# A change to a kernel

A Trainium2 kernel in raw Bass. Each change is traced through the code before it is run; then its result is given, and at the end why.

## The inputs

From the reference program:

~~~python
D_MODEL = 1024
BATCH = 1
SEQ = 512
DEPTH = 2
POOL_WIDTH = D_MODEL // 4
FOURIER_WIDTH = D_MODEL // 4
ATTN_WIDTH = D_MODEL // 2
POOL_WINDOWS = (2, 4, 8, 16)
N_POOL_GROUPS = len(POOL_WINDOWS)
POOL_GROUP_DIM = POOL_WIDTH // N_POOL_GROUPS
N_FOURIER_GROUPS = 4
FOURIER_GROUP_DIM = FOURIER_WIDTH // N_FOURIER_GROUPS
ATTN_HEADS = 4
ATTN_HEAD_DIM = ATTN_WIDTH // (2 * ATTN_HEADS)
ATTN_V_DIM = 2 * ATTN_HEAD_DIM
Q_BLOCK = 128
D_FF = 2816
IN_COLS = POOL_WIDTH + FOURIER_WIDTH + 3 * ATTN_WIDTH
NORM_EPS = 1e-6
HEAD_DIM = 64
N_HEADS_MOBA = 6
N_HEADS_DIL = 6
N_HEADS_MEM = 4
D_MOBA = N_HEADS_MOBA * HEAD_DIM
D_DIL = N_HEADS_DIL * HEAD_DIM
D_MEM = N_HEADS_MEM * HEAD_DIM
D_MIX = D_MOBA + D_DIL + D_MEM
D_IN = 4 * D_MOBA + 4 * D_DIL + 2 * D_MEM
N_MEM = 256
MOBA_BLOCK = 256
MOBA_TOPK = 3
MOBA_Q_CHUNK = 32
DIL_PATTERNS = ((128, 1), (512, 4), (2048, 16))
ROPE_THETA = 10000.0
EPS = 1e-6
_drawn_inputs = setup_inputs
def setup_inputs(seed=0):
    out = dict(first_inputs(seed))
    for name, value in second_inputs(seed + 1).items():
        if name != "x":
            out[name + "_2"] = value
    return out
def setup_inputs(seed=0):
    import zlib
    import numpy as np
    out = dict(_drawn_inputs(seed))
    spreads = {}
    factors = {'mem_2': 2.718, 'norm_g_2': 8.0, 'mem_norm_g_2': 8.0, 'qk_g_2': 8.0}
    for name, (base, spread) in spreads.items():
        noise = np.random.default_rng([zlib.crc32(name.encode()), seed]).standard_normal(out[name].shape)
        drawn = base * np.exp(spread * noise) if base else spread * noise
        out[name] = __import__('jax').numpy.asarray(drawn.astype(out[name].dtype))
    for name, factor in factors.items():
        out[name] = (out[name] * factor).astype(out[name].dtype)
    return out
~~~

## The kernel

This version passes the check below. Parts that the changes do not touch are left out, as marked.

~~~python
from contextlib import ExitStack
import math
import numpy as np
import concourse.bass as bass
from concourse import mybir
F32 = mybir.dt.float32
F32R = mybir.dt.float32r
ALU = mybir.AluOpType
ACT = mybir.ActivationFunctionType
AX_X = mybir.AxisListType.X
P = 128
D = 1024
T = 512
KB = D // P
TB = T // P
LAYERS = 2
FF = 2816
FB = FF // P
PANEL = 2048
LO_PARTS = 4
EPS = 1e-6
MASKED = -1e30
# ... lines 23 to 29 left out
LAYER2_PANELS = 2 * GROUPS + OUT_PANELS
BASE2 = LAYERS * LAYER1_PANELS
ALL_PANELS = BASE2 + LAYERS * LAYER2_PANELS
# ... lines 33 to 38 stand in the diff
SLOPES = [2.0 ** (-8.0 * (i + 1) / HEADS1) for i in range(HEADS1)]
PAD = 8
WINDOWS = (2, 4, 8, 16)
TOE = 2 * T - P
G_FFN1, G_MIX, G_FFN2, G_POOL, G_HEAD, G_KEEP, G_LAM, NV1 = 0, 8, 16, 24, 26, 30, 31, 32
G_NORM, G_MEM, G_QK, NV2 = 0, 8, 16, 32
C_ID, C_MEAN, C_HALF, C_HEAD, C_EPS = range(5)
NC = 5 * P + 1
# ... lines 47 to 54 left out
    + [("pool", c, None) for c in range(2)]
    + [("four", c, 11 if c else None) for c in range(2)]
)
# ... lines 58 to 63 stand in the diff
NORMED_BEFORE = [sum(u[0] in NORMED for u in MIX_UNITS[:i]) for i in range(NU + 1)]
SPLIT_BEFORE = [sum(u[0] not in WHOLE for u in MIX_UNITS[:i]) for i in range(NU + 1)]
READY_BEFORE = [sum(u[3] is None for u in MIX_UNITS[:i]) for i in range(NU + 1)]
# ... lines 67 to 71 left out
class Stage:
    def __init__(self, l, gi, branch):
        self.l, self.gi, self.branch = l, gi, branch
        self.memory = branch is None
# ... lines 76 to 90 left out
    stage = here if i >= 0 else before
# ... lines 92 to 98 left out
    before = None
# ... lines 100 to 104 left out
        before = here
    for s in range(LAG_Y):
        step(None, before, s, tail)
def shape_constants():
    i = np.arange(P)
    consts = np.zeros((P, NC), np.float64)
# ... lines 111 to 117 left out
    causal = np.where(lag >= 0, 0.0, MASKED)
    count = ((lag <= 128).astype(int) + (lag % 4 == 0) + (lag % 16 == 0)) * (lag >= 0)
    dilated = np.where(count > 0, np.log(np.maximum(count, 1)), MASKED)
# ... lines 121 to 127 left out
    sign = np.where(i % 64 < 32, -1.0, 1.0)[:, None]
    rope = np.stack([np.cos(ang).T[i % 32], sign * np.sin(ang).T[i % 32]], 1)
    c64 = 2 * np.pi * np.outer(np.arange(64), np.arange(64)) / 64
    chan = np.zeros((P, 2, P))
    for g in range(2):
        s = slice(64 * g, 64 * g + 64)
        chan[s, 0, s] = np.cos(c64) / 8
        chan[s, 1, s] = np.sin(c64) / 8
    cs = 2 * np.pi * (np.outer(t, t) % T) / T
    seq = np.stack([np.cos(cs), -np.sin(cs)]) / math.sqrt(T)
    seq = seq.reshape(2, TB, P, T).transpose(0, 2, 1, 3).reshape(2, P, PANEL)
# ... lines 139 to 145 stand in the diff
def build(nc, x, mem, stream, vecs1, vecs2, final_g, lamv, consts, dist, masks, recip, rope, out):
    ctx = ExitStack()
    with ctx:
        def sb(name, shape, dt=F32, stack=ctx):
            return stack.enter_context(nc.sbuf_tensor(name, shape, dt))
        def sem(name):
            return ctx.enter_context(nc.semaphore(name))
        x_sb = sb("x_sb", [P, KB, T])
        h_hi = sb("h_hi", [P, KB, T], F32R)
        h_lo = sb("h_lo", [P, KB, T], F32R)
        raw = sb("raw", [P, 2, PANEL])
        w_hi = sb("w_hi", [P, 2, PANEL], F32R)
        w_lo = sb("w_lo", [P, 2, PANEL], F32R)
        cst = sb("cst", [P, NC])
        v1_all = sb("v1_all", [P, LAYERS * NV1])
        v2_all = sb("v2_all", [P, LAYERS * NV2])
        fin_g = sb("fin_g", [P, KB])
# ... lines 163 to 169 left out
        ms = sb("ms", [P, 2, T])
        guess = sb("guess", [P, 2, T])
        newt = sb("newt", [P, 2, T])
        hraw = sb("hraw", [P, 2, T])
        mx = sb("mx", [P, 2, 2])
        nmx = sb("nmx", [P, 2, 2])
# ... lines 176 to 179 left out
        eps = cst[:, NC - 1:NC]
# ... lines 181 to 186 left out
        first = ExitStack()
# ... lines 188 to 192 left out
        q_sb = sb("q_sb", [P, HEADS1, T], F32, mix)
# ... lines 194 to 201 left out
        bias = sb("bias", [P, 2, TOE], F32, mix)
        dist_sb = sb("dist_sb", [P, TOE], F32, mix)
        prob1 = sb("prob1", [P, 2, 2, T], F32, mix)
# ... lines 205 to 217 left out
        mask = sb("mask", [P, 2, T], F32, two)
# ... lines 219 to 228 left out
        xs = sb("xs", [P, 2, T], F32, two)
        qk = sb("qk", [P, 2, T], F32, two)
# ... lines 231 to 237 stand in the diff
        raw_ready = [sem("raw_ready0"), sem("raw_ready1")]
        hi_split = sem("hi_split")
# ... lines 240 to 267 left out
        bias_ready = sem("bias_ready")
        s_scores = sem("s_scores")
        s_max = sem("s_max")
        s_exp = sem("s_exp")
        s_att = sem("s_att")
        s_tr = sem("s_tr")
        s_thi = sem("s_thi")
# ... lines 275 to 280 stand in the diff
        mem_sum = sem("mem_sum")
        mem_guess = sem("mem_guess")
# ... lines 283 to 297 left out
        t_scores, t_max, t_exp, t_att, t_tr, t_thi = (
# ... lines 299 to 303 left out
        stored = sem("stored")
        block = ctx.enter_context(nc.Block())
# ... lines 306 to 313 stand in the diff
                    sp.dma_start(raw[:, bass.ds(s, 1), :],
                                 stream[bass.ds(2 * i + s, 1)].rearrange("a p n -> p a n")
                                 ).then_inc(raw_ready[s], 16)
            def turn(l, gi, j):
                rot = 12 * l + 2 * (gi - 2) + j
                sp.wait_ge(xs_ready, rot + 1)
                if rot:
                    sp.wait_ge(hn_rot, rot)
                for i in range(4):
                    o, n = 32 * i, 32 * (i ^ 1)
                    sp.dma_start(hraw[o:o + 32, 1, :], xs[n:n + 32, j, :]).then_inc(turned, 16)
            for p in range(BASE2 + 2, ALL_PANELS + SPARE_PANELS):
                sp.wait_ge(lo_split, LO_PARTS * (p - 1))
                sp.dma_start(raw[:, p % 2, :], stream[p]).then_inc(raw_ready[p % 2], 16)
                l, at = divmod(p - BASE2, LAYER2_PANELS)
# ... lines 329 to 331 left out
            for i in range(KB):
                sp.wait_ge(x_ready, 8 * (3 * LAYERS + LAYERS) + DONE_ORDER.index(i) + 1)
                sp.dma_start(out[:, i, :], x_sb[:, i, :]).then_inc(stored, 16)
            sp.wait_ge(stored, 16 * KB)
# ... lines 336 to 346 left out
        def _(pe):
# ... lines 348 to 428 left out
            def mixer1(l, n, p0):
# ... lines 430 to 491 left out
                def fill(s):
# ... lines 493 to 513 left out
                    elif s >= UNITS1:
                        if s == UNITS1:
                            panel(p0 + MIX_PANELS)
                            pe.wait_ge(s_max, u0 + UNITS1)
                            pe.wait_ge(unit_lo, lo0 + NU)
                        for k in range(s - UNITS1, KB - 1 if s == UNITS1 + 5 else s - UNITS1 + 1):
                            if k >= 4:
                                pe.wait_ge(s_y, HEADS1 * l + k - 3)
                            for g in range(2):
                                project(0, g, 1, k, k)
                        if s == UNITS1 + 5:
# ... lines 525 to 531 stand in the diff
                        finish(FILL_STEPS[s], mm)
                pe.wait_ge(unit_lo, lo0 + BEFORE1)
                u0 = UNITS1 * l
                for s in range(UNITS1 + 6):
                    if s < UNITS1:
                        h, b = units1[s]
                        if s >= 1:
                            pe.wait_ge(s_max, u0 + s)
                        for j in range(2):
                            r, c = slice(64 * j, 64 * j + 64), slice(P * b, P * b + P)
                            mm = pe.matmul(ps[:, j, :], q_sb[r, h, c], k_sb[r, h, :], start=True, stop=True)
                        mm.then_inc(s_scores, 1)
                    if 3 <= s <= UNITS1 + 2:
# ... lines 545 to 550 left out
                                              att1[:, u % 2, P * kb:P * kb + P], const(C_ID))
                        mm.then_inc(s_tr, 1)
                    if s >= 5 and (s - 5) % 2 == 1 and s - 5 < UNITS1:
# ... lines 554 to 560 stand in the diff
                            mm = pe.matmul(ps[:, 6 + h % 2, q], v_sb[:, kb, c], at_sb[:, kb, q],
                                           start=kb == 0, stop=kb == TB - 1)
                        mm.then_inc(s_o, 1)
# ... lines 564 to 570 stand in the diff
                                  start=False, stop=True).then_inc(s_osum, 1)
                    fill(s)
                project_out(p0 + MIX_PANELS, 1, lambda k: pe.wait_ge(s_y, HEADS1 * l + k - 3),
# ... lines 574 to 576 left out
            def mem_chunk(c, p, act_hi, act_lo, width):
# ... lines 578 to 610 left out
            def attention_step(here, before, s, produce):
                unit = lagged(here, before, s, 0)
                if unit:
# ... lines 614 to 618 left out
                    elif not stage.memory:
                        pe.wait_ge(t_exp if u == 0 and before.memory else t_max, stage.u0 + u)
# ... lines 621 to 631 left out
                if unit:
# ... lines 633 to 638 left out
                    for h in range(2):
                        for kb in range(stage.widths[u] // P):
                            if stage.memory:
                                n = 256 * h + P * kb
                                dst, src = ps[:, 2 + u % 2, n:n + P], att2[:, h, 256 * (u % 2) + P * kb:256 * (u % 2) + P * kb + P]
# ... lines 644 to 698 left out
            def stack2(l):
# ... lines 700 to 703 left out
                for c in range(4):
                    pe.wait_ge(x_ready, 8 * n + DONE_ORDER.index(c) + 1)
# ... lines 706 to 731 left out
                def tail(s):
# ... lines 733 to 735 left out
                    if s == 0:
                        panel(p0 + 2 * GROUPS)
                        pe.wait_ge(t_max, UNITS2 * (l + 1))
# ... lines 739 to 746 left out
                        for g in range(2):
                            project(1, g, 1, Y_ORDER[s - 2], s - 2)
# ... lines 749 to 758 stand in the diff
                mixer_p0 = p0 + FFN_PANELS
                mixer1(l, 3 * l + 1, mixer_p0)
# ... lines 761 to 764 left out
        def _(act):
            def split(p, s):
                act.wait_ge(raw_ready[s], 8 * (p - s) + 16)
                for half in range(2):
                    c = slice(PANEL // 2 * half, PANEL // 2 * (half + 1))
                    act.activation(w_hi[:, s, c], raw[:, s, c], ACT.Copy).then_inc(hi_split, 1)
# ... lines 771 to 784 stand in the diff
                w = slice(0, width)
                act.activation(guess[:, :, w], ms[:, :, w], ACT.Abs_reciprocal_sqrt)
                act.drain()
# ... lines 788 to 794 stand in the diff
                    act.activation(slot, x_sb[:, DONE_ORDER[i], :], ACT.Square).then_inc(square_ready, 1)
                def high(i):
                    m = DONE_ORDER[i]
                    act.activation(h_hi[:, m, :], x_sb[:, m, :], ACT.Copy,
                                   scale=gain[:, m:m + 1]).then_inc(h_hi_ready, 1)
                if h_used:
                    for i in range(KB - 2):
                        act.wait_ge(x_ready, 8 * n + i + 1)
                        square(i)
                    act.wait_ge(panel_done, last_panel + 1)
                for i in range(KB):
                    act.wait_ge(x_ready, 8 * n + i + 1)
# ... lines 807 to 812 stand in the diff
                    square(i)
                act.wait_ge(mean_ready, n + 1)
                guesses(ps[:, SUM_BANK, :], T, guess_ready)
            def gained2(n, gain, last_panel, h_used):
                def square(i):
                    act.activation(y[:, i, :], x_sb[:, DONE_ORDER[i], :], ACT.Square).then_inc(square_ready, 1)
                def high(i):
                    m = DONE_ORDER[i]
                    act.activation(h_hi[:, m, :], x_sb[:, m, :], ACT.Copy,
                                   scale=gain[:, m:m + 1]).then_inc(h_hi_ready, 1)
# ... lines 823 to 833 left out
            def feed_forward(F, p0, odd, before_two=False):
                def two_silu(i):
                    for e in range(2):
                        split_after(p0 + 2 * i + e, (odd + e) % 2)
                        act.wait_ge(gate_in, FB * F + 2 * i + e + 1)
                        act.activation(hraw[:, e, :], hraw[:, e, :], ACT.Silu).then_inc(silu_ready, 1)
                if F == 0:
                    two_silu(0)
                    act.wait_ge(in_two, 16)
                    act.activation(mem_sqs[:], mem_sb[:], ACT.Square).then_inc(mem_sq, 1)
# ... lines 844 to 849 left out
                    act.activation(newt[:, 1, 0:256], guess[:, 1, 0:256], ACT.Square).then_inc(mem_guess, 1)
# ... lines 851 to 853 left out
                for d in range(DOWN_PANELS - 1):
                    split_after(pd + d, (odd + d) % 2)
                    if before_two and d == 7:
                        load_memory()
                        act.dma_start(mask[:].rearrange("p a n -> p (a n)"), masks).then_inc(in_two, 16)
                        act.dma_start(rope_sb[:].rearrange("p a n -> p (a n)"), rope).then_inc(in_two, 16)
            def mixer1(l, p0):
                act.dma_start(dist_sb[:], dist).then_inc(in_mix, 16)
                act.dma_start(rec_sb[:].rearrange("p a n -> p (a n)"), recip).then_inc(in_mix, 16)
                def unit_high(i):
                    kind, c, bank, ends = MIX_UNITS[i]
# ... lines 865 to 870 left out
                    src, scale = hraw[:, i % 2, :] if kind in NORMED else ps[:, bank, :], 1.0
                    if kind == "a":
                        dst = apad[:, c, PAD:PAD + T]
                    elif kind in ("f", "yf"):
                        dst = f_hi[:, c, :]
                    elif kind == "fc":
                        dst = fc_hi[:, c, :]
                    elif kind == "four":
                        dst = h_hi[:, 2 + c, :]
                    else:
                        dst, scale = h_hi[:, c, :], gain1(l, G_POOL)[:, c:c + 1]
                    act.activation(dst, src, ACT.Copy, scale=scale).then_inc(unit_hi, 1)
                for i in range(BEFORE1):
                    kind, c, bank, ends = MIX_UNITS[i]
                    if (kind, c) == ("v", 0):
                        split_after(p0 + 7, 0)
                    if ends is not None and (kind, c) != ("a", 1):
                        split_after(p0 + ends, (ends + 1) % 2)
                    if kind not in WHOLE:
                        unit_high(i)
# ... lines 891 to 897 stand in the diff
                act.wait_ge(unit_lo, NU * l + BEFORE1)
                for s in range(UNITS1 + 7):
                    if s - 1 in FILL_STEPS:
                        unit_high(FILL_STEPS[s - 1])
                    if s >= 6 and (s - 6) % TB == TB - 1 and s - 6 < UNITS1:
                        h = (s - 6) // TB
                        act.wait_ge(s_o, 2 * (HEADS1 * l + h + 1))
                        act.activation(sq[:, 0, :], ps[:, 6 + h % 2, :], ACT.Square).then_inc(s_osq, 1)
# ... lines 906 to 916 stand in the diff
                            head_bias(s // TB + 1)
                    if 3 <= s <= UNITS1 + 2:
# ... lines 919 to 921 left out
                        if b % 2 == 0 and h:
                            act.wait_ge(s_o, 2 * (HEADS1 * l + h) - 1 + b // 2)
# ... lines 924 to 929 stand in the diff
                            split_after(p0 + ends, (ends + 1) % 2)
                    if s == 4:
# ... lines 932 to 934 left out
            def head_norm_in(j, bank, width, gain):
                w = slice(0, width)
                g = v2_all[:, bass.ds(gain, 1)]
                act.activation(xs[:, j, w], ps[:, bank, w], ACT.Copy, scale=g)
                act.activation(sq[:, j, w], ps[:, bank, w], ACT.Square).then_inc(hn_in, 1)
            def mean_square(i, j, bank, width):
                w = slice(0, width)
                act.wait_ge(hn_mm, i + 1)
                act.activation(ms[:, j, w], ps[:, bank, w], ACT.Identity, bias=eps).then_inc(hn_ms, 1)
            def query_out(l, gi):
                G = GROUPS * l + gi
                act.wait_ge(chunk_ready, 2 * G + 1)
                act.activation(sq[:, 0, :], ps[:, 6, :], ACT.Square).then_inc(hn_in, 1)
                act.wait_ge(hn_out, G)
                act.activation(xs[:, 0, :], ps[:, 6, :], ACT.Copy,
                               scale=v2_all[:, bass.ds(NV2 * l + G_QK + 2 * gi, 1)]).then_inc(xs_ready, 1)
            def key_out(l, gi):
                p = BASE2 + LAYER2_PANELS * l + 2 * gi
                act.wait_ge(panel_done, p + 1)
                act.activation(xs[:, 1, :], ps[:, 4, :], ACT.Copy,
                               scale=v2_all[:, bass.ds(NV2 * l + G_QK + 2 * gi + 1, 1)]).then_inc(xs_ready, 1)
                act.activation(sq[:, 1, :], ps[:, 4, :], ACT.Square).then_inc(hn_in, 1)
# ... lines 957 to 961 left out
            def attention_step(here, before, s, produce):
# ... lines 963 to 966 left out
                if unit:
# ... lines 968 to 972 left out
                    if stage.memory:
                        src = ps[:, 2 + u % 2, :].rearrange("p (h k n) -> p h k n", h=2, k=2)
                    else:
                        src = ps[:, 2:4, 0:P * kbs].rearrange("p h (k n) -> p h k n", k=kbs)
                    act.activation(pt[:, :, 0:kbs, P * b:P * b + P], src, ACT.Copy).then_inc(t_thi, 1)
                unit = lagged(here, before, s, LAG_ATT)
                if unit and not unit[0].memory:
# ... lines 980 to 983 left out
                    for h in range(2):
                        ins = act.activation(att2[:, h, w], prob2[:, h, w], ACT.Copy, scale=rsum[:, u % 2, h:h + 1])
                    ins.then_inc(t_att, 1)
                unit = lagged(here, before, s, 0)
                if unit:
                    stage, u = unit
                    act.wait_ge(t_max, stage.u0 + u + 1)
                    for h in range(2):
                        if stage.memory:
                            w, src = slice(256 * (u % 2), 256 * (u % 2) + 256), ps[:, h, 0:256]
# ... lines 994 to 1000 stand in the diff
                    key_out(here.l, here.gi + 1)
                if here and here.last and s == 0:
                    second_split(here.l, here.gi)
                if here and not here.memory and s == 4:
                    act.wait_ge(v_tr, 7 * here.l + here.gi)
                    for h in range(2):
                        c = slice(64 * h, 64 * h + 64)
                        ins = act.activation(vp[:, :, h, c], ps[:, 5, :].rearrange("p (t n) -> p t n", t=TB)[:, :, c],
                                             ACT.Copy)
                    ins.then_inc(v_thi, 1)
# ... lines 1011 to 1023 left out
            def stack2(l):
# ... lines 1025 to 1030 left out
                qk = NV2 * l + G_QK
# ... lines 1032 to 1038 left out
                act.activation(hraw[:, 1, 0:256], ps[:, 3, 0:256], ACT.Copy).then_inc(v_in, 1)
# ... lines 1040 to 1051 left out
                act.activation(y[:, 2:4 - l, :], att2[:, n, :], ACT.Square).then_inc(scale_guess, 1)
# ... lines 1053 to 1058 left out
                for h in range(2):
                    ins = act.activation(
                        vm[:, :, :, h, 64 * h:64 * h + 64],
                        ps[:, 4, :].rearrange("p (t c n) -> p t c n", t=2, c=2)[:, :, :, 64 * h:64 * h + 64], ACT.Copy)
                ins.then_inc(v_thi, 1)
                act.wait_ge(panel_done, p0 + 4)
                split(p0 + 5, 1)
                query_out(l, 2)
                run_stages(l, attention_step, producer)
                for j in range(OUT_PANELS - (l + 1 < LAYERS)):
# ... lines 1069 to 1086 stand in the diff
                feed_forward(2 * l, p0, 0)
                gained(3 * l + 1, gain1(l, G_MIX), p0 + FFN_PANELS - 1, 0)
                mixer1(l, p0 + FFN_PANELS)
                gained(3 * l + 2, gain1(l, G_FFN2), p2 - 1, 0, True)
                feed_forward(2 * l + 1, p2, 1, l + 1 == LAYERS)
                if l + 1 < LAYERS:
                    gained(3 * l + 3, gain1(l + 1, G_FFN1), p2 + FFN_PANELS - 1, 1)
            for l in range(LAYERS):
                stack2(l)
# ... lines 1096 to 1103 stand in the diff
                                         op0=ALU.subtract, op1=ALU.mult, reverse0=True)
                dve.drain()
            def remainder(dst, src, hi):
                return dve.tensor_tensor(dst, src, hi.bitcast(F32), ALU.subtract)
            def low(n, i, gain):
                m = DONE_ORDER[i]
                dve.wait_ge(h_hi_ready, 8 * n + i + 1)
                dve.scalar_tensor_tensor(out=h_lo[:, m, :], in0=x_sb[:, m, :], scalar=gain[:, m:m + 1],
                                         in1=h_hi[:, m, :].bitcast(F32), op0=ALU.mult,
                                         op1=ALU.subtract).then_inc(h_ready, 1)
            def add_squares(n):
# ... lines 1115 to 1121 left out
                dve.tensor_tensor(sq[:, 0, :], ps[:, 7, :], sq[:, 0, :], ALU.add).then_inc(square_sum, 1)
            def add_squares2(n, weighted):
                def add(out, i, acc, w):
# ... lines 1125 to 1128 left out
                for i, m in enumerate(DONE_ORDER):
# ... lines 1130 to 1134 left out
                    else:
# ... lines 1136 to 1138 left out
                        ins = add(y[:, 0, :] if last else ps[:, 6, :], i, ps[:, 6, :], None)
                    dve.drain()
                ins.then_inc(square_sum, 1)
            def update(done, scale, n=None, gain=None, lag=1):
                for i in range(KB + lag):
                    if i < KB:
                        m = DONE_ORDER[i]
                        dve.wait_ge(*done(i))
                        dve.scalar_tensor_tensor(out=x_sb[:, m, :], in0=ps[:, m, :], scalar=scale, in1=x_sb[:, m, :],
                                                 op0=ALU.mult, op1=ALU.add).then_inc(x_ready, 1)
# ... lines 1149 to 1152 left out
            def feed_forward(n, F, p0, o0, next_n, next_gain):
                dve.wait_ge(guess_ready, n + 1)
                newton(T)
                def two_gated(i):
                    for e in range(2):
                        dve.wait_ge(panel_done, p0 + 2 * i + e + 1)
                        c = bass.ds(2 * i + e, 1)
                        dve.tensor_tensor(hraw[:, e, :], ps[:, 2 * e, :], rstd, ALU.mult).then_inc(gate_in, 1)
                        dve.tensor_tensor(sq[:, e, :], ps[:, 2 * e + 1, :], rstd, ALU.mult).then_inc(gate_up_out, 1)
# ... lines 1162 to 1168 left out
                if n == 0:
# ... lines 1170 to 1175 left out
                    dve.tensor_tensor(mem_sqs[:, 0, 0:256], mem_sqs[:, 0, 0:256], mem_sqs[:, 0, 256:512],
                                      ALU.add).then_inc(mem_sq, 1)
# ... lines 1178 to 1201 left out
            def pool_block(l, c):
# ... lines 1203 to 1227 left out
                remainder(m_lo[:, c, :], hraw[:, c, :], m_hi[:, c, :]).then_inc(pooled, 1)
            def mixer1(l, n, p0):
# ... lines 1230 to 1235 left out
                def unit_done(i):
                    kind, c, bank, ends = MIX_UNITS[i]
# ... lines 1238 to 1241 left out
                def unit_whole(i):
                    kind, c, bank, ends = MIX_UNITS[i]
                    src = ps[:, bank, :]
                    unit_done(i)
                    if kind == "v":
# ... lines 1247 to 1253 stand in the diff
                    kind, c, bank, ends = MIX_UNITS[i]
                    src = ps[:, bank, :]
                    if kind in NORMED:
                        unit_done(i)
                        src = hraw[:, i % 2, :]
                        dve.scalar_tensor_tensor(out=src, in0=ps[:, bank, :], scalar=1.0, in1=rstd,
# ... lines 1260 to 1262 left out
                    if kind == "a":
                        ins = dve.memset(tick[:], 0.0)
                    elif kind in ("f", "yf"):
                        ins = remainder(f_lo[:, c, :], src, f_hi[:, c, :])
                    elif kind == "fc":
                        ins = remainder(fc_lo[:, c, :], src, fc_hi[:, c, :])
                    elif kind == "four":
                        ins = remainder(h_lo[:, 2 + c, :], src, h_hi[:, 2 + c, :])
                    else:
                        ins = dve.scalar_tensor_tensor(out=h_lo[:, c, :], in0=src,
                                                       scalar=v1_all[:, NV1 * l + G_POOL + c:NV1 * l + G_POOL + c + 1],
                                                       in1=h_hi[:, c, :].bitcast(F32), op0=ALU.mult, op1=ALU.subtract)
                    ins.then_inc(unit_lo, 1)
                for i in range(BEFORE1):
                    kind, c, bank, ends = MIX_UNITS[i]
# ... lines 1278 to 1287 left out
                u0 = UNITS1 * l
                for s in range(UNITS1 + 8):
                    if s < UNITS1:
                        h, b = units1[s]
                        dve.wait_ge(s_scores, u0 + s + 1)
                        if b == 0:
                            dve.wait_ge(bias_ready, HEADS1 * l + h + 1)
                        if s >= 2:
# ... lines 1296 to 1306 stand in the diff
                        if u >= 2:
                            dve.wait_ge(s_tr, u0 + u - 1)
                        h, b = units1[u]
                        first = ssum[:, u % 2, 0:1]
                        dve.reciprocal(rsum[:, u % 2, 1:2], ssum[:, u % 2, 1:2])
                        dve.tensor_scalar(dg[:, h, P * b:P * b + P], const(C_ID), first, first, ALU.mult, ALU.mult)
                        dve.drain()
                        dve.scalar_tensor_tensor(out=rsum[:, u % 2, 0:1], in0=rsum[:, u % 2, 1:2], scalar=nlam_all[:, l:l + 1],
                                                 in1=first, op0=ALU.mult, op1=ALU.mult)
                        dve.drain()
                        dve.scalar_tensor_tensor(out=att1[:, u % 2, :], in0=prob1[:, u % 2, 1, :],
                                                 scalar=rsum[:, u % 2, 0:1], in1=prob1[:, u % 2, 0, :],
# ... lines 1319 to 1330 stand in the diff
                        remainder(h_lo[:, 4 + h, :], hraw[:, 0, :], h_hi[:, 4 + h, :]).then_inc(s_y, 1)
                project_out(p0 + MIX_PANELS, 18 * l + KB - 1, n + 1, v1_all[:, NV1 * l + G_FFN2:NV1 * l + G_FFN2 + KB])
            def head_root(G, width):
                dve.wait_ge(hn_guess, G + 1)
                newton(width, 2)
            def head_norm(width, scales, dst):
                w = slice(0, width)
                for j in range(2):
                    ins = dve.scalar_tensor_tensor(out=dst[:, j, w], in0=xs[:, j, w], scalar=scales[j],
                                                   in1=guess[:, j, w], op0=ALU.mult, op1=ALU.mult)
                ins.then_inc(hn_out, 1)
            def attention_step(here, before, s, produce):
                unit = lagged(here, before, s, 0)
                if unit:
                    stage, u = unit
                    b, w = u % TB, slice(0, stage.widths[u])
# ... lines 1347 to 1360 stand in the diff
                        ins = dve.tensor_tensor(y[:, 6 + c, :], ps[:, 2 + c, :], scale2[:], ALU.mult)
                    ins.then_inc(gate_raw, 1)
                if here and s == 4 and not here.last:
# ... lines 1364 to 1370 stand in the diff
                    o = 256 * (u % 2) if stage.memory else 0
                    w = slice(o, o + stage.widths[u])
                    dve.wait_ge(t_exp, stage.u0 + u + 1)
                    if stage.memory and u >= 2:
                        dve.wait_ge(t_tr, stage.u0 + u - 1)
                    ins = dve.reciprocal(rsum[:, u % 2, :], ssum[:, u % 2, :])
                    if stage.memory:
                        dve.drain()
                        for h in range(2):
                            ins = dve.tensor_scalar(att2[:, h, w], prob2[:, h, w], rsum[:, u % 2, h:h + 1], None, ALU.mult)
                        ins.then_inc(t_att, 1)
                    else:
                        ins.then_inc(t_rsum, 1)
# ... lines 1384 to 1395 left out
            def head_ms(i, j, bank):
                dve.wait_ge(hn_mm, i + 1)
                dve.tensor_tensor(ms[:, j, :], ps[:, bank, :], eps2[:], ALU.add).then_inc(hn_ms, 1)
            def producer(l, gi):
# ... lines 1400 to 1402 left out
                def rotate(j):
# ... lines 1404 to 1407 left out
                    dve.tensor_tensor(xs[:, j, :], xs[:, j, :], hraw[:, 1, :], ALU.add).then_inc(hn_rot, 1)
                def step(s):
# ... lines 1410 to 1417 left out
                    if s == (4 if more else STEPS - 1):
                        dve.wait_ge(panel_done, p_gv + 1)
                        dve.tensor_tensor(hraw[:, 0, :], ps[:, 4, :], scale2[:], ALU.mult).then_inc(v_in, 1)
# ... lines 1421 to 1431 left out
            def stack2(l):
# ... lines 1433 to 1439 left out
                if l == 0:
                    dve.tensor_scalar(prob2[:, 1, :], ps[:, 6, :], EPS, None, ALU.add)
                    dve.drain()
                    dve.scalar_tensor_tensor(out=prob2[:, 0, :], in0=prob2[:, 1, :], scalar=EPS, in1=ps[:, 4, :],
                                             op0=ALU.mult, op1=ALU.add).then_inc(scale_in, 1)
                else:
                    dve.tensor_scalar(prob2[:, 0, :], ps[:, 6, :], EPS, None, ALU.add).then_inc(scale_in, 1)
# ... lines 1447 to 1477 left out
                if l + 1 < LAYERS:
                    dve.wait_ge(t_o, GROUPS * (l + 1))
                    memory_norm(l + 1)
                    dve.memset(vm[:], 0.0)
                    project_out(p0 + 2 * GROUPS, 18 * LAYERS + OUT_PANELS * l, n + 1,
# ... lines 1483 to 1489 stand in the diff
            dve.wait_ge(lam_exp, 1)
            e = hraw[:, 1, 8:12].rearrange("p (l n) -> p l n", l=LAYERS)
            dve.tensor_tensor(nlam_all[:], e[:, :, 1], e[:, :, 0], ALU.subtract)
            dve.drain()
            dve.tensor_tensor(nlam_all[:], nlam_all[:],
                              v1_all[:].rearrange("p (l n) -> p l n", l=LAYERS)[:, :, G_LAM], ALU.subtract)
            for l in range(LAYERS):
                heads = v1_all[:, NV1 * l + G_HEAD:NV1 * l + G_HEAD + HEADS1]
# ... lines 1498 to 1508 stand in the diff
                dve.drain()
                feed_forward(3 * l, 2 * l, p0, 18 * l, 3 * l + 1, v1_all[:, NV1 * l + G_MIX:NV1 * l + G_MIX + KB])
                mixer1(l, 3 * l + 1, p0 + FFN_PANELS)
                if l + 1 < LAYERS:
                    after = v1_all[:, NV1 * (l + 1) + G_FFN1:NV1 * (l + 1) + G_FFN1 + KB]
# ... lines 1514 to 1522 left out
def weight_stream(inp, const):
    out = np.zeros((ALL_PANELS + SPARE_PANELS, P, PANEL), np.float32)
    at = 0
# ... lines 1526 to 1530 left out
        both = np.stack([gate.reshape(D, FB, P), up.reshape(D, FB, P)], 2).reshape(D, 2 * FF)
# ... lines 1532 to 1555 left out
        for branch in range(2):
# ... lines 1557 to 1564 left out
def kernel(**inputs):
# ... lines 1566 to 1571 left out
    vecs1 = [np.concatenate([
# ... lines 1573 to 1575 left out
    vecs2 = [np.concatenate([
# ... lines 1577 to 1598 left out
~~~

## The check

Each version is built for the chip and then run in the instruction-level simulator with its race detector on. The run must end, and the outputs must be finite and agree with the reference within bounds. A version can fail by a data race, a semaphore race, a deadlock, NaN or inf, wrong values, a read of memory that it has not written, or a refusal by the build. The simulator fills memory that was never written with NaN and refuses most reads of bytes that still belong to an earlier tile.

## Change 1, to the kernel above

~~~diff
--- before.py
+++ after.py
@@ -33,6 +33,7 @@
 SPARE_PANELS = 2
 DOWN_ORDER = [4, 5, 6, 7, 0, 1, 2, 3]
 DONE_ORDER = [0, 1, 4, 6, 7, 5, 2, 3]
+X_PAIRS = [0, 4, 6, 2]
 SUM_BANK = 4
 HEADS1 = 4
 UNITS1 = HEADS1 * TB
@@ -58,6 +59,7 @@
 BEFORE1 = 20
 MIX_UNITS = [(kind, c, i % 4 if i < BEFORE1 else 2 + c, ends) for i, (kind, c, ends) in enumerate(MIX_ORDER)]
 FILL_STEPS = {5: 20, 7: 21, 8: 22, 9: 23, 10: 24, 11: 25}
+NORM_STEPS = {UNITS1 + 1: 0, UNITS1 + 2: 1, UNITS1 + 4: 2, UNITS1 + 7: 3}
 WHOLE = ("q", "k", "v")
 NORMED = ("a", "f")
 NU = len(MIX_UNITS)
@@ -139,7 +141,7 @@
     f = np.float32
     return {
         "consts": consts.astype(f), "dist": dist.astype(f),
-        "masks": np.stack([causal, dilated], 1).reshape(P, 2 * TOE).astype(f),
+        "masks": np.stack([-causal, -dilated], 1).reshape(P, 2 * TOE).astype(f),
         "recip": recip.reshape(P, 2 * T).astype(f), "rope": rope.reshape(P, 2 * T).astype(f),
         "chan": chan.reshape(P, 2 * P).astype(f), "seq": seq.astype(f),
     }
@@ -231,7 +233,8 @@
         prob2 = sb("prob2", [P, 2, T], F32, two)
         two.close()
         ps = ctx.enter_context(nc.psum_tensor("ps", [P, 8, 512], F32))
-        in_x = sem("in_x")
+        in_x = [sem(f"in_x{i}") for i in range(len(X_PAIRS))]
+        in_cst = sem("in_cst")
         in_small = sem("in_small")
         in_mix = sem("in_mix")
         in_two = sem("in_two")
@@ -275,6 +278,8 @@
         s_o = sem("s_o")
         s_osq = sem("s_osq")
         s_osum = sem("s_osum")
+        s_oms = sem("s_oms")
+        s_oraw = sem("s_oraw")
         s_oguess = sem("s_oguess")
         s_y = sem("s_y")
         mem_sq = sem("mem_sq")
@@ -306,8 +311,10 @@
         units1 = [(h, b) for h in range(HEADS1) for b in range(TB)]
         @block.sync
         def _(sp):
-            for s in range(2):
-                sp.dma_start(raw[:, s, :], stream[s]).then_inc(raw_ready[s], 16)
+            sp.dma_start(raw[:, 0, :], stream[0]).then_inc(raw_ready[0], 16)
+            for i, m in enumerate(X_PAIRS):
+                sp.dma_start(x_sb[:, m:m + 2, :], x.rearrange("p (k n) -> p k n", k=KB)[:, m:m + 2, :]).then_inc(in_x[i], 16)
+            sp.dma_start(raw[:, 1, :], stream[1]).then_inc(raw_ready[1], 16)
             with sp.Fori(1, BASE2 // 2 + 1) as i:
                 for s in range(2):
                     sp.wait_ge(lo_split, LO_PARTS * (2 * i + s - 1))
@@ -525,7 +532,7 @@
                             panel(p0 + MIX_PANELS + 1)
                             for g in range(2):
                                 if g:
-                                    pe.wait_ge(s_oguess, HEADS1 * (l + 1))
+                                    pe.wait_ge(s_oms, HEADS1 * (l + 1))
                                 for k in range(KB - 1):
                                     project(1, g, 0, k, k)
                     if s in FILL_STEPS:
@@ -554,7 +561,7 @@
                         h, b = units1[s - 5]
                         pe.wait_ge(s_thi, u0 + s - 4)
                         if h and b == 1:
-                            pe.wait_ge(s_oguess, HEADS1 * l + h)
+                            pe.wait_ge(s_oms, HEADS1 * l + h)
                         q = slice(P * (b - 1), P * (b + 1))
                         for kb in range(TB):
                             c = slice(P * h, P * h + P)
@@ -564,7 +571,7 @@
                     if s >= 6 and (s - 6) % TB == TB - 1 and s - 6 < UNITS1:
                         h = (s - 6) // TB
                         if h:
-                            pe.wait_ge(s_y, HEADS1 * l + h)
+                            pe.wait_ge(s_oraw, (HEADS1 - 1) * l + h)
                         pe.matmul(ps[:, 7 - h % 2, :], const(C_EPS), dg[:, h, :], start=True, stop=False)
                         pe.wait_ge(s_osq, HEADS1 * l + h + 1)
                         pe.matmul(ps[:, 7 - h % 2, :], const(C_HEAD), sq[:, 0, :],
@@ -749,10 +756,11 @@
                 run_stages(l, attention_step, producer, beside_last, tail)
                 project_out(p0 + 2 * GROUPS, 0, lambda i: pe.wait_ge(y_ready, 8 * l + i + 1), Y_ORDER,
                             (KB - 1, STEPS - 2, 0, 0))
-            pe.wait_ge(in_small, 16 * 5)
+            pe.wait_ge(in_small, 16 * 4)
             pe.wait_ge(lam_in, 1)
             pe.matmul(ps[:, 7, 0:4], newt[0:64, 0, 0:P], hraw[0:64, 0, 0:4],
                       start=True, stop=True).then_inc(lam_mm, 1)
+            pe.wait_ge(in_cst, 16)
             for l in range(LAYERS):
                 p0 = LAYER1_PANELS * l
                 feed_forward(3 * l, 2 * l, p0, 0)
@@ -771,14 +779,10 @@
             def split_after(p, s):
                 act.wait_ge(panel_done, p + 1)
                 split(p + 2, s)
-            def guesses(src, width, done, whole=False):
+            def guesses(src, width, done):
                 w = slice(0, width)
-                if whole:
-                    act.activation(guess[:, 0, w], src, ACT.Abs_reciprocal_sqrt)
-                    act.activation(ms[:, 0, w], src, ACT.Copy)
-                else:
-                    act.activation(guess[:, 0, w], src, ACT.Abs_reciprocal_sqrt, bias=eps)
-                    act.activation(ms[:, 0, w], src, ACT.Identity, bias=eps)
+                act.activation(guess[:, 0, w], src, ACT.Abs_reciprocal_sqrt, bias=eps)
+                act.activation(ms[:, 0, w], src, ACT.Identity, bias=eps)
                 act.drain()
                 act.activation(newt[:, 0, w], guess[:, 0, w], ACT.Square).then_inc(done, 1)
             def pair_guesses(width):
@@ -788,7 +792,7 @@
                 act.activation(newt[:, :, w], guess[:, :, w], ACT.Square).then_inc(hn_guess, 1)
             def gain1(l, at):
                 return v1_all[:, NV1 * l + at:NV1 * l + at + KB]
-            def gained(n, gain, last_panel=None, odd=0, h_used=False):
+            def gained(n, gain, last_panel=None, odd=0, h_used=False, begin=False):
                 def square(i):
                     slot = (sq[:, 0, :], sq[:, 1, :], hraw[:, 0, :], hraw[:, 1, :],
                             ps[:, 4, :], ps[:, 6, :], ps[:, 7, :], ps[:, 5, :])[i]
@@ -807,6 +811,8 @@
                     high(i)
                     if i < 4 and not h_used:
                         square(i)
+                if begin:
+                    split(1, 1)
                 if last_panel is not None:
                     split_after(last_panel, odd)
                 for i in range(KB - 2 if h_used else 4, KB):
@@ -891,7 +897,12 @@
                 def head_bias(h):
                     if h >= 2:
                         act.wait_ge(s_max, UNITS1 * l + TB * (h - 1))
-                    act.activation(bias[:, h % 2, :], dist_sb[:], ACT.Copy, scale=-SLOPES[h]).then_inc(bias_ready, 1)
+                    act.activation(bias[:, h % 2, :], dist_sb[:], ACT.Copy, scale=SLOPES[h]).then_inc(bias_ready, 1)
+                def head_guess(h):
+                    act.drain()
+                    act.activation(guess[:, h % 2, :], ms[:, h % 2, :], ACT.Abs_reciprocal_sqrt)
+                    act.drain()
+                    act.activation(newt[:, h % 2, :], guess[:, h % 2, :], ACT.Square).then_inc(s_oguess, 1)
                 u0 = UNITS1 * l
                 act.wait_ge(in_mix, 32 * l + 32)
                 head_bias(0)
@@ -906,11 +917,15 @@
                     if s >= 7 and (s - 7) % TB == TB - 1 and s - 7 < UNITS1:
                         h = (s - 7) // TB
                         act.wait_ge(s_osum, HEADS1 * l + h + 1)
-                        guesses(ps[:, 7 - h % 2, :], T, s_oguess, whole=True)
+                        if h >= 2:
+                            act.wait_ge(s_y, HEADS1 * l + h - 1)
+                        act.activation(ms[:, h % 2, :], ps[:, 7 - h % 2, :], ACT.Copy).then_inc(s_oms, 1)
+                        if h >= 2 and s > UNITS1 + 2:
+                            head_guess(h)
                     if s < UNITS1:
                         act.wait_ge(s_max, u0 + s + 1)
                         for j in range(2):
-                            ins = act.activation(prob1[:, s % 2, j, :], prob1[:, s % 2, j, :], ACT.Exp,
+                            ins = act.activation(prob1[:, s % 2, j, :], prob1[:, s % 2, j, :], ACT.Exp, scale=-1.0,
                                                  bias=nmx[:, s % 2, j:j + 1], accum_out=ssum[:, s % 2, j:j + 1])
                         ins.then_inc(s_exp, 1)
                         if s % TB == 0 and s // TB + 1 < HEADS1:
@@ -924,6 +939,11 @@
                         act.activation(at_sb[:, :, P * b:P * b + P],
                                        ps[:, 4 + u % 2, :].rearrange("p (k n) -> p k n", k=TB),
                                        ACT.Copy).then_inc(s_thi, 1)
+                    if s == UNITS1:
+                        head_guess(0)
+                        head_guess(1)
+                    if s == UNITS1 + 2:
+                        head_guess(2)
                     if s - 1 in FILL_STEPS:
                         ends = MIX_UNITS[FILL_STEPS[s - 1]][3]
                         if ends is not None:
@@ -994,7 +1014,8 @@
                         else:
                             w = slice(0, stage.widths[u])
                             src = prob2[:, h, w]
-                        ins = act.activation(prob2[:, h, w], src, ACT.Exp, bias=nmx[:, u % 2, h:h + 1],
+                        ins = act.activation(prob2[:, h, w], src, ACT.Exp, scale=1.0 if stage.memory else -1.0,
+                                             bias=nmx[:, u % 2, h:h + 1],
                                              accum_out=ssum[:, u % 2, h:h + 1])
                     ins.then_inc(t_exp, 1)
                 if here and not here.last and s == 0:
@@ -1069,18 +1090,18 @@
                     split_after(p0 + 2 * GROUPS + j, j % 2)
             def load_memory():
                 act.dma_start(memn[:].rearrange("p k n -> p (k n)"), mem).then_inc(in_two, 16)
-            act.dma_start(x_sb[:].rearrange("p k n -> p (k n)"), x).then_inc(in_x, 16)
-            for dst, src in ((cst, consts), (v1_all, vecs1), (v2_all, vecs2), (fin_g, final_g)):
+            for dst, src in ((v1_all, vecs1), (v2_all, vecs2), (fin_g, final_g)):
                 act.dma_start(dst[:], src).then_inc(in_small, 16)
             act.dma_start(hraw[0:64, 1, 0:8], lamv).then_inc(in_small, 16)
+            act.dma_start(cst[:], consts).then_inc(in_cst, 16)
             act.dma_start(mem_sb[:].rearrange("p k n -> p (k n)"), mem).then_inc(in_two, 16)
-            for s in range(2):
-                split(s, s)
             act.wait_ge(lam_mm, 1)
             act.activation(hraw[:, 1, 8:12], ps[:, 7, 0:4], ACT.Exp).then_inc(lam_exp, 1)
-            act.wait_ge(in_small, 16 * 5)
+            split(0, 0)
+            act.wait_ge(in_small, 16 * 4)
             act.wait_ge(gains_ready, 1)
-            gained(0, gain1(0, G_FFN1))
+            act.wait_ge(in_cst, 16)
+            gained(0, gain1(0, G_FFN1), begin=True)
             for l in range(LAYERS):
                 p0 = LAYER1_PANELS * l
                 p2 = p0 + LAYER1_PANELS - FFN_PANELS
@@ -1096,8 +1117,8 @@
         @block.vector
         def _(dve):
             rstd = guess[:, 0, :]
-            def newton(width, slots=1):
-                at = (slice(None), slice(0, slots), slice(0, width))
+            def newton(width, slots=1, first=0):
+                at = (slice(None), slice(first, first + slots), slice(0, width))
                 dve.scalar_tensor_tensor(out=newt[at], in0=ms[at], scalar=0.5, in1=newt[at], op0=ALU.mult, op1=ALU.mult)
                 dve.drain()
                 dve.scalar_tensor_tensor(out=guess[at], in0=newt[at], scalar=1.5, in1=guess[at],
@@ -1247,7 +1268,7 @@
                         ins = dve.tensor_scalar(v_sb[:, c, :], src, tok_rstd[:, c:c + 1], None, ALU.mult)
                     else:
                         ins = dve.scalar_tensor_tensor(out=(q_sb if kind == "q" else k_sb)[:, c, :], in0=src,
-                                                       scalar=0.125 if kind == "q" else 1.0,
+                                                       scalar=-0.125 if kind == "q" else 1.0,
                                                        in1=rstd, op0=ALU.mult, op1=ALU.mult)
                     ins.then_inc(unit_lo, 1)
                 def unit_low(i):
@@ -1296,11 +1317,10 @@
                             dve.wait_ge(s_att, u0 + s - 1)
                         dve.memset(tick[:], 0.0)
                         for j in range(2):
-                            dve.tensor_tensor_reduce(prob1[:, s % 2, j, :], ps[:, j, :],
-                                                     bias[:, h % 2, T - P - P * b:2 * T - P - P * b],
-                                                     1.0, -3e38, ALU.add, ALU.max, mx[:, s % 2, j:j + 1])
-                        dve.drain()
-                        dve.tensor_scalar(nmx[:, s % 2, :], mx[:, s % 2, :], -1.0, None, ALU.mult).then_inc(s_max, 1)
+                            ins = dve.tensor_tensor_reduce(prob1[:, s % 2, j, :], ps[:, j, :],
+                                                           bias[:, h % 2, T - P - P * b:2 * T - P - P * b],
+                                                           1.0, 3e38, ALU.add, ALU.min, nmx[:, s % 2, j:j + 1])
+                        ins.then_inc(s_max, 1)
                     if 1 <= s <= UNITS1:
                         u = s - 1
                         dve.wait_ge(s_exp, u0 + u + 1)
@@ -1319,12 +1339,17 @@
                                                  op0=ALU.mult, op1=ALU.add).then_inc(s_att, 1)
                     if s - 1 in FILL_STEPS:
                         unit_low(FILL_STEPS[s - 1])
-                    if s >= 8 and (s - 8) % TB == TB - 1 and s - 8 < UNITS1:
-                        h = (s - 8) // TB
+                    if s >= 6 and (s - 6) % TB == TB - 1 and s - 6 < UNITS1 - TB:
+                        h = (s - 6) // TB
+                        dve.wait_ge(s_osq, HEADS1 * l + h + 1)
+                        dve.tensor_copy(q_sb[:, h, :], ps[:, 6 + h % 2, :]).then_inc(s_oraw, 1)
+                    if s in NORM_STEPS:
+                        h = NORM_STEPS[s]
                         dve.wait_ge(s_oguess, HEADS1 * l + h + 1)
-                        newton(T)
-                        dve.scalar_tensor_tensor(out=hraw[:, 0, :], in0=ps[:, 6 + h % 2, :], scalar=v1_all[:, NV1 * l + G_HEAD + h:NV1 * l + G_HEAD + h + 1],
-                                                 in1=rstd, op0=ALU.mult, op1=ALU.mult)
+                        newton(T, first=h % 2)
+                        src = q_sb[:, h, :] if h < HEADS1 - 1 else ps[:, 6 + h % 2, :]
+                        dve.scalar_tensor_tensor(out=hraw[:, 0, :], in0=src, scalar=v1_all[:, NV1 * l + G_HEAD + h:NV1 * l + G_HEAD + h + 1],
+                                                 in1=guess[:, h % 2, :], op0=ALU.mult, op1=ALU.mult)
                         dve.drain()
                         dve.tensor_copy(h_hi[:, 4 + h, :], hraw[:, 0, :])
                         dve.drain()
@@ -1347,14 +1372,16 @@
                     dve.wait_ge(t_scores, stage.u0 + u + 1)
                     if stage.memory:
                         dve.tensor_reduce(mx[:, u % 2, :], ps[:, 0:2, w], AX_X, ALU.max)
+                        dve.drain()
+                        dve.tensor_scalar(nmx[:, u % 2, :], mx[:, u % 2, :], -1.0, None, ALU.mult).then_inc(t_max, 1)
                     else:
                         dve.wait_ge(t_att, stage.u0 + u - (u == 0 and before.memory))
                         dve.memset(tick[:], 0.0)
                         for h in range(2):
-                            dve.tensor_tensor_reduce(prob2[:, h, w], ps[:, h, w], mask[:, stage.branch, T - P - P * b:T],
-                                                     1.0, -3e38, ALU.add, ALU.max, mx[:, u % 2, h:h + 1])
-                    dve.drain()
-                    dve.tensor_scalar(nmx[:, u % 2, :], mx[:, u % 2, :], -1.0, None, ALU.mult).then_inc(t_max, 1)
+                            ins = dve.tensor_tensor_reduce(prob2[:, h, w], ps[:, h, w],
+                                                           mask[:, stage.branch, T - P - P * b:T],
+                                                           1.0, 3e38, ALU.add, ALU.min, nmx[:, u % 2, h:h + 1])
+                        ins.then_inc(t_max, 1)
                 if here and here.memory and s == 0:
                     dve.wait_ge(panel_done, BASE2 + LAYER2_PANELS * here.l + 4)
                     for c in range(2):
@@ -1364,7 +1391,7 @@
                     G = GROUPS * here.l + here.gi + 1
                     head_ms(2 * G + 1, 1, 7)
                 if here and s == 6 and not here.last:
-                    head_norm(T, (0.125, 1.0), qk)
+                    head_norm(T, (-0.125, 1.0), qk)
                 unit = lagged(here, before, s, LAG_ATT)
                 if unit:
                     stage, u = unit
@@ -1483,7 +1510,7 @@
                                 v2_all[:, NV2 * (l + 1) + G_NORM:NV2 * (l + 1) + G_NORM + KB])
                 else:
                     project_out(p0 + 2 * GROUPS, 18 * LAYERS + OUT_PANELS * l)
-            dve.wait_ge(in_small, 16 * 5)
+            dve.wait_ge(in_small, 16 * 4)
             dve.memset(newt[0:64, 0, 0:P], 1.0)
             dve.drain()
             dve.tensor_tensor(hraw[0:64, 0, 0:4], hraw[0:64, 1, 0:4], hraw[0:64, 1, 4:8], ALU.mult).then_inc(lam_in, 1)
@@ -1498,11 +1525,12 @@
                 dve.tensor_scalar(heads, heads, v1_all[:, NV1 * l + G_KEEP:NV1 * l + G_KEEP + 1], None, ALU.mult)
             dve.tensor_tensor(fin_sq[:], fin_g[:], fin_g[:], ALU.mult)
             dve.tensor_tensor(fin_g2[:], fin_g[:], v2_all[:, G_NORM:G_NORM + KB], ALU.mult).then_inc(gains_ready, 1)
-            dve.wait_ge(in_x, 16)
-            for i in range(KB):
+            for i, m in enumerate(DONE_ORDER):
+                dve.wait_ge(in_x[X_PAIRS.index(m // 2 * 2)], 16)
                 dve.engine_nop().then_inc(x_ready, 1)
-            for i in range(KB):
-                low(0, i, v1_all[:, G_FFN1:G_FFN1 + KB])
+                if i:
+                    low(0, i - 1, v1_all[:, G_FFN1:G_FFN1 + KB])
+            low(0, KB - 1, v1_all[:, G_FFN1:G_FFN1 + KB])
             add_squares(0)
             for l in range(LAYERS):
                 p0 = LAYER1_PANELS * l
~~~

### Trace

1. The hunks in order.
- Constants: `X_PAIRS`, `NORM_STEPS = {17:0, 18:1, 20:2, 23:3}`; masks negated.
- Semaphores: `in_x` is a list of four; `in_cst`, `s_oms`, `s_oraw` are new.
- SP: panel 0, four x pairs, panel 1.
- PE: two waits go from `s_oguess` to `s_oms`, one from `s_y` to `s_oraw`; `in_small` 5 to 4, plus an `in_cst` wait.
- ACT: `guesses` loses `whole`; `gained` gets `begin`; bias sign; `head_guess`; osum is copied into `ms[:, h % 2]`; exp scale -1; preamble reordered.
- DVE: `newton(first=)`; q scale -0.125; the reduce uses min into `nmx`; o is copied into `q_sb[:, h]`; norms follow `NORM_STEPS`; second-stack min and `head_norm(-0.125)`; preamble interleaved.

2. Signs, layer 1. PSUM holds -score because q is scaled by -0.125. Bias is `+SLOPES[h]*dist`, formerly its negative. So `prob1` = -(score + old bias), and min with initial 3e38 gives -(max), which is `nmx`. ACT takes exp(-1·prob1 + nmx) = exp(score' - max). In the second stack a masked element is a large positive and becomes exp of a large negative, 0. The values agree.

3. Signs, second stack. `-causal` and `-dilated` match -score from `head_norm(T, (-0.125, 1.0), qk)`, and the exp has scale -1 for non-memory stages. Does a memory stage get a negated query? That call runs at step 6 of stage `here`, for group gi+1. `turn` counts `gi - 2`, and `query_out(l, 2)` comes just before `run_stages`, so the call serves groups from 2 on. The memory query's scaling is in left-out lines that the diff does not alter, and its stage keeps max, negate and scale 1.0. Consistent as far as printed.

4. `nmx` now comes straight from the accumulating reduce, with the increment on the second one only. VectorE is FIFO, so the first is older. Does a reduce overwrite a value still being read? At step s slot s%2 was read by exp s-2; DVE at s-1 waited `s_exp` >= u0+s-1. Second stack: `t_att` for the preceding unit covers u-2; at u=0 after memory it waits for u0-1 attentions, covering unit u0-2, which has slot 0. DVE reads no new accumulator, so the removed drain guarded only the removed negate. One PSUM input per reduce is legal.

5. Preamble x. Pairs load 0-1, 4-5, 6-7, 2-3. For `DONE_ORDER` m=0,1 index 0; m=4 index 1; m=6,7 index 2; m=5 index 1; m=2,3 index 3. Each nop follows its own semaphore at 16, one DMA each. Trip i=1: nop gives `x_ready` 2, then `low(0,0)` waits `h_hi_ready` 1, which ACT gives after `x_ready` 1. Last: nop 8, low 6, then low 7. No cycle.

6. Preamble constants. `in_small` now has v1, v2, final_g and lamv: 64 = 16*4. Who reads `cst` before `in_cst`? PE's lambda matmul uses `newt` and `hraw`; ACT waits before `gained(0)`, whose `guesses` uses `eps`. DVE's printed preamble does not read `cst`; its `const(C_ID)` in the mixer comes after `guess_ready`, which ACT raises after its `in_cst` wait. Ordered transitively.

7. Does moving `split(1, 1)` stall anything? It needs only panel 1's DMA, and precedes the `mean_ready` wait, as the old split did. PE gets panel 0 from `split(0, 0)`, after `lam_exp`, whose inputs need no panel. Square 3 overwrites `hraw[:, 1]`: DVE's read of `hraw[:, 1, 8:12]` precedes `gains_ready`, which ACT waited for.

8. Banks of the head norm. o_h is in 6+h%2, osum_h in 7-h%2.
- h=0: o in 6 (PE steps 6, 8), osum in 7 (step 9).
- h=1: o in 7 at step 10 after `s_oms` 1, the copy out of osum_0. osum_1 in 6 at step 13 after `s_oraw` 1, the copy of o_0 at DVE step 9.
- h=2: o in 6 at 14 after `s_oms` 2; osum in 7 at 17 after `s_oraw` 2 (DVE 13).
- h=3: o in 7 at 18 after `s_oms` 3; osum in 6 at 21 after `s_oraw` 3 (DVE 17).

Layer 1 adds 3 to `s_oraw` and 4 to `s_oms`, as `(HEADS1 - 1) * l + h` and `HEADS1 * l + h` say. DVE's copy waits `s_osq`, so ACT's square of the same bank is finished. No collision.

9. Is `q_sb[:, h]` free? Head 0's scores are steps 0-3, overwritten at 9; head 1's 4-7, at 13; head 2's 8-11, at 17. DVE has passed `s_scores` for later units each time. The norms read at 17, 18 and 20, with drains between; head 3 reads bank 7 directly.

10. Slots of `ms`, `guess`, `newt`. ACT copies at 10, 14, 18, 22. At 18 it waits `s_y` 4l+1, given by norm 0 at DVE 17, which waits `s_oguess` 1 from ACT 16. At 22 it waits 4l+2, norm 1 at DVE 18. Guess 2 is made at step 18 (the test `s > UNITS1 + 2` is false there), guess 3 at 22: four per layer. Norm 2 at DVE 20 and norm 3 at 23 lie within `range(UNITS1 + 8)`. `head_guess` begins with a drain, so its read of `ms` follows the copy.

11. `head_guess(0)` at ACT 16 overwrites `rstd`. Last fill is unit 25 at DVE 12; ACT has waited `s_max` for unit 15, issued at DVE 15. Safe. Slot 1 of `guess` once carried the memory norm. Could it be kept across mixer1? Its consumer is left out; but `memory_norm(l + 1)` runs after the head norms have filled both slots through `pair_guesses`, which points to separate storage. Not closed by a printed line.

12. Deadlock search at the end. PE 18 waits ACT 18, which waits PE 17's osum and DVE 17; DVE 17 waits ACT 17's square and ACT 16, fed by PE 16. PE 21 projects chunks 5 and 6 on `s_y` 2 and 3: DVE 20 needs only ACT 18. PE's second output panel at g=1 waits `s_oms` 4(l+1), from ACT 22, which needs osum_3, issued before `fill(21)`, and norm 1. Acyclic. `s_oms` suffices there because the guesses now read `ms`, not PSUM; bank 7 is read by norm 3, whose `s_y` gates chunk 7.

13. Weighing: no printed line gives a fault. The riskiest new access is PE's osum_h into the bank of o_{h-1} before that head is normalised; `pe.wait_ge(s_oraw, (HEADS1 - 1) * l + h)` closes it. What remains is unseen uses of slot 1 of `guess`, `newt` and `ms`. The forecast is a pass.

Verdict before the run: it passes the check (chance of passing: 85 in 100).

### Result

The version passed the check. It also gave the right result on a Trainium2 chip.

## Why change 1 passed

A near version failed with a data race:

~~~text
PsumBankConflict: PSUM bank conflict (core 0): DVE READ(ps) and the earlier Activation READ(ps) both use PSUM bank 6, partitions 0-31, and nothing orders them: the earlier instruction is Activation instruction #205 and engine DVE is only synchronized with Activation instructions through #204.
Prior Instruction I-8969 : ACT Activation wait:S[s_o]>=2 out=[dt.float32@sq_set:[[1024, 128], [1, 512]]] in=[dt.float32@ps_set+3072:[[4096, 128], [1, 512]], 0, 1, 0] func=ActivationFunctionType.Square  update:S[s_osq]++1
Current Instruction I-11082 : DVE TensorCopy wait:S[s_o]>=2 out=[dt.float32@q_sb_set:[[2048, 128], [1, 512]]] in=[dt.float32@ps_set+3072:[[4096, 128], [1, 512]]]  update:S[s_oraw]++1
~~~

From that version to this one:

~~~diff
--- before.py
+++ after.py
@@ -1342,5 +1342,5 @@
                     if s >= 6 and (s - 6) % TB == TB - 1 and s - 6 < UNITS1 - TB:
                         h = (s - 6) // TB
-                        dve.wait_ge(s_o, 2 * (HEADS1 * l + h + 1))
+                        dve.wait_ge(s_osq, HEADS1 * l + h + 1)
                         dve.tensor_copy(q_sb[:, h, :], ps[:, 6 + h % 2, :]).then_inc(s_oraw, 1)
                     if s in NORM_STEPS:
~~~

The place where this could most easily break is the new DVE copy `dve.tensor_copy(q_sb[:, h, :], ps[:, 6 + h % 2, :])`. It reads the same bank as ACT's `act.activation(sq[:, 0, :], ps[:, 6 + h % 2, :], ACT.Square).then_inc(s_osq, 1)`. The PSUM page says that two engines on one bank and quadrant collide even when both only read, so PE having finished the bank is not enough.

In this version the copy waits `dve.wait_ge(s_osq, HEADS1 * l + h + 1)`, and the square raises `s_osq` when it completes. The two reads are therefore in sequence. The near version waited on `s_o` instead. Its message names exactly this pair for head 0: the Square and the TensorCopy both carry `wait:S[s_o]>=2`, both read bank 6, and DVE is synchronized with ACT only through #204 while the Square is #205. The differing line is the only one between them.

The later reuse of the banks also holds. `s_oraw` rises 3 times a layer, at DVE steps 9, 13 and 17, which matches `(HEADS1 - 1) * l + h` for heads 1 to 3. PE waits on `s_oms` before it writes o over an osum bank. The norms of heads 0 to 2 then read `q_sb`, not PSUM.

The trace in hindsight. The forecast was right. Step 8 decided it: "DVE's copy waits `s_osq`, so ACT's square of the same bank is finished" is the order that the near version lacks. Step 13, however, ranked PE's osum write behind `s_oraw` as the riskiest access; the run that failed points to the copy's own wait. 

Step 3 rested partly on left-out lines for the memory query's sign, and step 11 left open whether slot 1 of `guess` carries a value across the mixer. The passing check and the right result on the chip settle both for this version.

To carry over. When a change makes a second engine read a PSUM bank that another engine also reads, check that it waits on that reader's completion and not merely on the matmul that both wait for, since the PSUM page counts two reads of one bank and quadrant as a collision.
